# PE warm-up matmuls, earlier first-tile starts, paired gate batches in the mixed rounds, and a re-split output tail

A Trainium2 kernel in raw Bass, reviewed for correctness before it was run.

## The reference

~~~python
import math, functools
import jax, jax.numpy as jnp
from jax import lax
import numpy as np
D_MODEL = 2048
BATCH = 1
SEQ = 256
DEPTH = 1
DEC_BATCH = 8
DEC_SEQ = 1
PAST_LEN = 2048
PAGE_SIZE = 128
CONV_WIDTH = D_MODEL // 2
RET_WIDTH = D_MODEL - CONV_WIDTH
RET_HEADS = 8
RET_HEAD_DIM = RET_WIDTH // RET_HEADS
CONV_K = 3
RET_CHUNK = 128
ROPE_BASE = 10000.0
IN_WIDTH = 3 * CONV_WIDTH + 4 * RET_WIDTH
PEER_HEADS = 8
PEER_NKEYS = 128
PEER_N = PEER_NKEYS * PEER_NKEYS
PEER_QDIM = 256
PEER_HALF = PEER_QDIM // 2
PEER_TOPK = 16
PEER_TOKEN_BLOCK = 128
EPS = 1e-6
GN_EPS = 1e-5
kernel_name = "hymba_conv_retention_peer_step"
def rmsnorm(x, g):
    xf = x.astype(jnp.float32)
    y = xf * lax.rsqrt(jnp.mean(xf * xf, axis=-1, keepdims=True) + EPS) * g.astype(jnp.float32)
    return y.astype(x.dtype)
def rotary(x, pos):
    half = x.shape[-1] // 2
    inv = ROPE_BASE ** (-jnp.arange(half, dtype=jnp.float32) / half)
    ang = pos.astype(jnp.float32)[:, None] * inv[None, :]
    cos = jnp.cos(ang)[None, :, None, :]
    sin = jnp.sin(ang)[None, :, None, :]
    x1, x2 = x[..., :half], x[..., half:]
    return jnp.concatenate([x1 * cos - x2 * sin, x1 * sin + x2 * cos], axis=-1)
def retention(q, k, v, s0):
    b, t, nh, d = q.shape
    c = math.gcd(t, RET_CHUNK)
    n = t // c
    log_g = jnp.log(1.0 - 2.0 ** (-5.0 - jnp.arange(nh, dtype=jnp.float32)))
    i = jnp.arange(c, dtype=jnp.float32)
    diff = i[:, None] - i[None, :]
    decay = jnp.where(diff[None] >= 0, jnp.exp(jnp.maximum(diff, 0.0)[None] * log_g[:, None, None]), 0.0)
    xi = jnp.exp((i[:, None] + 1.0) * log_g[None, :])
    zeta = jnp.exp((c - 1.0 - i[:, None]) * log_g[None, :])
    g_c = jnp.exp(c * log_g)
    def to_chunks(a):
        return a.reshape(b, n, c, nh, d).transpose(1, 0, 2, 3, 4)
    def step(s, blk):
        qc, kc, vc = blk
        sc = jnp.einsum('bnhd,bmhd->bhnm', qc, kc) * decay[None]
        o_in = jnp.einsum('bhnm,bmhe->bnhe', sc, vc)
        o_cross = jnp.einsum('bnhd,bhde->bnhe', qc, s) * xi[None, :, :, None]
        s_new = g_c[None, :, None, None] * s + jnp.einsum('bmhd,bmhe->bhde', kc * zeta[None, :, :, None], vc)
        return s_new, o_in + o_cross
    s_fin, out = lax.scan(step, s0, (to_chunks(q), to_chunks(k), to_chunks(v)))
    out = out.transpose(1, 0, 2, 3, 4).reshape(b, t, nh, d)
    return out, s_fin
def mixer(h, conv_buf, ret_state, pos, w_in, conv_w, ret_gn_g, ret_gn_b, w_out):
    b, t, _ = h.shape
    proj = jnp.einsum('btd,de->bte', h, w_in)
    cuts = [CONV_WIDTH, 2 * CONV_WIDTH, 3 * CONV_WIDTH,
            3 * CONV_WIDTH + RET_WIDTH, 3 * CONV_WIDTH + 2 * RET_WIDTH, 3 * CONV_WIDTH + 3 * RET_WIDTH]
    bg, cg, hc, q, k, v, g = jnp.split(proj, cuts, axis=-1)
    u = cg * hc
    full = jnp.concatenate([conv_buf.astype(u.dtype), u], axis=1)
    conv_out = sum([full[:, j:j + t] * conv_w[j] for j in range(CONV_K)])
    y_conv = bg * conv_out
    new_buf = full[:, t:]
    qh = rotary(q.reshape(b, t, RET_HEADS, RET_HEAD_DIM).astype(jnp.float32), pos)
    kh = rotary(k.reshape(b, t, RET_HEADS, RET_HEAD_DIM).astype(jnp.float32), pos) * (RET_HEAD_DIM ** -0.5)
    vh = v.reshape(b, t, RET_HEADS, RET_HEAD_DIM).astype(jnp.float32)
    o, s_new = retention(qh, kh, vh, ret_state.astype(jnp.float32))
    mu = jnp.mean(o, axis=-1, keepdims=True)
    var = jnp.mean(jnp.square(o - mu), axis=-1, keepdims=True)
    o = ((o - mu) * lax.rsqrt(var + GN_EPS)).reshape(b, t, RET_WIDTH)
    o = o * ret_gn_g.astype(jnp.float32) + ret_gn_b.astype(jnp.float32)
    y_ret = (jax.nn.silu(g.astype(jnp.float32)) * o).astype(h.dtype)
    y = jnp.concatenate([y_conv, y_ret], axis=-1)
    out = jnp.einsum('bte,ed->btd', y, w_out)
    return out, new_buf.astype(conv_buf.dtype), s_new.astype(ret_state.dtype)
def peer(h, w_q, sub_keys, u_tab, v_tab):
    b, t, d = h.shape
    nt = b * t
    blk = math.gcd(nt, PEER_TOKEN_BLOCK)
    xb_all = h.reshape(nt // blk, blk, d)
    def block(xb):
        q = jnp.einsum('td,de->te', xb, w_q).reshape(blk, PEER_HEADS, 2, PEER_HALF).astype(jnp.float32)
        sc = jnp.einsum('thcd,hckd->thck', q, sub_keys.astype(jnp.float32))
        v1, i1 = lax.top_k(sc[:, :, 0], PEER_TOPK)
        v2, i2 = lax.top_k(sc[:, :, 1], PEER_TOPK)
        cand = (v1[..., :, None] + v2[..., None, :]).reshape(blk, PEER_HEADS, PEER_TOPK * PEER_TOPK)
        cidx = (i1[..., :, None] * PEER_NKEYS + i2[..., None, :]).reshape(blk, PEER_HEADS, PEER_TOPK * PEER_TOPK)
        best, pos = lax.top_k(cand, PEER_TOPK)
        idx = jnp.take_along_axis(cidx, pos, axis=-1)
        gate = jax.nn.softmax(best, axis=-1)
        u = u_tab[idx]
        act = jax.nn.gelu(jnp.einsum('td,thkd->thk', xb, u).astype(jnp.float32), approximate=False)
        w = (gate * act).astype(xb.dtype)
        return jnp.einsum('thk,thkd->td', w, v_tab[idx])
    return lax.map(block, xb_all).reshape(b, t, d)
def trunk(x, conv_bufs, ret_states, pos, norm_mix_g, w_in, conv_w, ret_gn_g, ret_gn_b, w_out,
          norm_ffn_g, peer_w_q, peer_sub_keys, peer_u, peer_v, norm_final_g):
    new_conv, new_ret = [], []
    for l in range(DEPTH):
        mix, cb, rs = mixer(rmsnorm(x, norm_mix_g[l]), conv_bufs[l], ret_states[l], pos,
                            w_in[l], conv_w[l], ret_gn_g[l], ret_gn_b[l], w_out[l])
        x = x + mix
        x = x + peer(rmsnorm(x, norm_ffn_g[l]), peer_w_q[l], peer_sub_keys[l], peer_u[l], peer_v[l])
        new_conv.append(cb)
        new_ret.append(rs)
    return rmsnorm(x, norm_final_g), jnp.stack(new_conv), jnp.stack(new_ret)
def setup_inputs(seed: int = 0) -> dict:
    key = jax.random.key(seed)
    ks = jax.random.split(key, 16)
    f32 = jnp.float32
    nrm = lambda k, s, sc: jax.random.normal(k, s, f32) * sc
    return {
        'x_prompt': nrm(ks[0], (BATCH, SEQ, D_MODEL), 1.0),
        'x_sample': nrm(ks[1], (DEC_BATCH, DEC_SEQ, D_MODEL), 1.0),
        'state_conv': nrm(ks[2], (DEPTH, DEC_BATCH, CONV_K - 1, CONV_WIDTH), 1.0),
        'state_ret': nrm(ks[3], (DEPTH, DEC_BATCH, RET_HEADS, RET_HEAD_DIM, RET_HEAD_DIM), 1.0),
        'norm_mix_g': 1.0 + nrm(ks[4], (DEPTH, D_MODEL), 0.02),
        'w_in': nrm(ks[5], (DEPTH, D_MODEL, IN_WIDTH), D_MODEL ** -0.5),
        'conv_w': nrm(ks[6], (DEPTH, CONV_K, CONV_WIDTH), CONV_K ** -0.5),
        'ret_gn_g': 1.0 + nrm(ks[7], (DEPTH, RET_WIDTH), 0.02),
        'ret_gn_b': nrm(ks[8], (DEPTH, RET_WIDTH), 0.02),
        'w_out': nrm(ks[9], (DEPTH, D_MODEL, D_MODEL), D_MODEL ** -0.5),
        'norm_ffn_g': 1.0 + nrm(ks[10], (DEPTH, D_MODEL), 0.02),
        'peer_w_q': nrm(ks[11], (DEPTH, D_MODEL, PEER_HEADS * PEER_QDIM), D_MODEL ** -0.5),
        'peer_sub_keys': nrm(ks[12], (DEPTH, PEER_HEADS, 2, PEER_NKEYS, PEER_HALF), PEER_HALF ** -0.5),
        'peer_u': nrm(ks[13], (DEPTH, PEER_N, D_MODEL), D_MODEL ** -0.5),
        'peer_v': nrm(ks[14], (DEPTH, PEER_N, D_MODEL), PEER_HEADS ** -0.5),
        'norm_final_g': 1.0 + nrm(ks[15], (D_MODEL,), 0.02),
    }
def reference(x_prompt, x_sample, state_conv, state_ret, norm_mix_g, w_in, conv_w, ret_gn_g, ret_gn_b,
              w_out, norm_ffn_g, peer_w_q, peer_sub_keys, peer_u, peer_v, norm_final_g):
    weights = (norm_mix_g, w_in, conv_w, ret_gn_g, ret_gn_b, w_out, norm_ffn_g,
               peer_w_q, peer_sub_keys, peer_u, peer_v, norm_final_g)
    p_conv0 = jnp.zeros((DEPTH, BATCH, CONV_K - 1, CONV_WIDTH), state_conv.dtype)
    p_ret0 = jnp.zeros((DEPTH, BATCH, RET_HEADS, RET_HEAD_DIM, RET_HEAD_DIM), state_ret.dtype)
    pos_p = jnp.arange(SEQ, dtype=jnp.int32)
    y_prompt, prompt_state_conv, prompt_state_ret = trunk(x_prompt, p_conv0, p_ret0, pos_p, *weights)
    pos_s = PAST_LEN + jnp.arange(DEC_SEQ, dtype=jnp.int32)
    y_sample, sample_state_conv, sample_state_ret = trunk(x_sample, state_conv, state_ret, pos_s, *weights)
    return (y_prompt, y_sample, prompt_state_conv, prompt_state_ret, sample_state_conv, sample_state_ret)
_drawn_inputs = setup_inputs
def setup_inputs(seed=0):
    import zlib
    import numpy as np
    out = dict(_drawn_inputs(seed))
    spreads = {}
    factors = {'ret_gn_g': 11.877, 'ret_gn_b': 12.096, 'norm_final_g': 20.664, 'norm_ffn_g': 12.939}
    for name, (base, spread) in spreads.items():
        noise = np.random.default_rng([zlib.crc32(name.encode()), seed]).standard_normal(out[name].shape)
        drawn = base * np.exp(spread * noise) if base else spread * noise
        out[name] = __import__('jax').numpy.asarray(drawn.astype(out[name].dtype))
    for name, factor in factors.items():
        out[name] = (out[name] * factor).astype(out[name].dtype)
    return out
~~~

## The kernel before

This version passed the check below.

Parts that the change does not touch are left out, as marked.

~~~python
from contextlib import ExitStack, contextmanager
import numpy as np
import concourse.bass as bass
from concourse import mybir
F32 = mybir.dt.float32
F32R = mybir.dt.float32r
U32 = mybir.dt.uint32
BF16 = mybir.dt.bfloat16
ALU = mybir.AluOpType
ACT = mybir.ActivationFunctionType
AX = mybir.AxisListType
P = 128
D = 2048
NPROMPT, NSAMPLE = 256, 8
T = NPROMPT + NSAMPLE
CH = D // P
HEADS = 8
HD = 128
PAST = 2048
NK, TOPK = 128, 16
SETS = 2 * HEADS
PICKS = HEADS * TOPK
EPS, GN_EPS = 1e-6, 1e-5
HALF = 8
HCOLS = HALF * P
RING = 4
BANKS = 4
SQ_RING = 4
FINAL = ((0, 4), (4, 4), (8, 4), (12, 2), (14, 1), (15, 1))
GROUP = 8
GROUPS = NK // GROUP
SPAN = 64
GB = 8
BATCHES = T // GB
STAGED = 3
BLOCKS = BATCHES // STAGED
QUAD = 4
QUADS = SPAN // QUAD
PARTS = 3
LEAD = 7
MIXED = GROUPS - LEAD
assert GROUPS * GROUP == 2 * SPAN and BATCHES * GB == T and BLOCKS * STAGED == BATCHES and GROUP == 2 * QUAD
T_HEADS, T_CONV, T_OUT, T_Q = 4 * HEADS, 3 * HEADS, CH, SETS
W_CONV = T_HEADS
W_OUT = W_CONV + T_CONV
W_Q = W_OUT + T_OUT
W_U0 = W_Q + T_Q
W_MAIN = W_U0 + GROUP
TILES_ROUND = 2 * GROUP
TILES = W_MAIN + (GROUPS - 1) * TILES_ROUND + GROUP
OUTS_ROUND = GROUP + CH
C_LEAD = W_U0
C_MAIN = C_LEAD + LEAD * GROUP
C_TAIL = C_MAIN + MIXED * TILES_ROUND
assert C_TAIL + (GROUPS - MIXED) * GROUP == TILES
assert W_CONV == BANKS * HEADS and W_CONV % (2 * BANKS) == 0
FREED_U0 = (T_HEADS + T_CONV) // BANKS
FREED_MAIN = FREED_U0 + LEAD * GROUP // BANKS
FREED_TAIL = FREED_MAIN + MIXED * OUTS_ROUND // BANKS
CONST_LOADS = 7
LEAD_TILES = LEAD * GROUP
ROUTE_AT = 32
ROUTE = ((LEAD + 1) * GROUP - ROUTE_AT) * T
BATCH_AT = 31
LEAD_BATCHES, ROUND_BATCHES = {}, {}
def place_batches():
    n = 0
    for k in range(BATCH_AT, LEAD_TILES):
        many = min(1 + (k - BATCH_AT) % 2, BATCHES - n)
        LEAD_BATCHES[k] = tuple(range(n, n + many))
        n += many
    assert n == BATCHES
    for g in range(1, MIXED):
        for k in (1, 4, 6, 9, 12, 14):
            if n < 2 * BATCHES:
                ROUND_BATCHES[g, k] = (n,)
                n += 1
    assert n == 2 * BATCHES and max(ROUND_BATCHES)[0] < GROUPS // 2 - 1
place_batches()
EXP_AT = 15
TURN_AT = 27
RECTS = ((0, 1, 16), (1, 3, 8), (4, 4, 3), (8, 8, 1))
NCAND = sum(na * nb for _, na, nb in RECTS)
ROW_LENGTHS = [nb for _, na, nb in RECTS for _ in range(na)]
ROW_STARTS = [sum(ROW_LENGTHS[:a]) for a in range(TOPK)]
TOK = ((0, 128), (128, 128), (256, 8))
ROWS = ((P, slice(0, 2)), (NSAMPLE, slice(2, 3)))
CHUNK_ORDER = [HEADS * part + h for h in range(HEADS) for part in (5, 4, 3, 6)] + \
              [HEADS * part + j for j in range(HEADS) for part in (2, 1, 0)]
CONSTS = {}
def layout_consts():
# ... lines 92 to 98 left out
NCONST = layout_consts()
KEEP = CONSTS["cosq"][0]
# ... lines 101 to 146 left out
def build(nc, halves, xT, conv_state, ret_state, norm_mix, conv_w, gn_g, gn_b, norm_ffn, keysT, norm_fin,
          consts, out_yT, out_conv, out_pret, out_sret):
    with ExitStack() as ctx:
        def sb(name, shape, dt=F32, scope=ctx):
            return scope.enter_context(nc.sbuf_tensor(name, shape, dt))
        def sem(name):
            return ctx.enter_context(nc.semaphore(name))
# ... lines 154 to 225 left out
        values = nc.dram_tensor("values", (P, NSAMPLE), F32).ap()
        gates = nc.dram_tensor("gates", (2 * QUADS, P, BLOCKS, QUAD, STAGED * GB), F32).ap()
# ... lines 228 to 281 left out
        gate_rest = carve(1, T)
        bank = [ctx.enter_context(nc.psum_tensor(f"bank{b}", [P, 512], F32)) for b in range(8)]
        ones, ident, iota = (keep[:, CONSTS[n][0]:sum(CONSTS[n])] for n in ("ones", "ident", "iota"))
        def table(name):
            a, n = CONSTS[name]
            return tables[:, a - KEEP:a - KEEP + n]
        raw_full = [sem(f"raw_full{s}") for s in range(RING)]
        hi_done = sem("hi_done")
        lo_done = sem("lo_done")
        half_used = sem("half_used")
        bank_free = [sem(f"bank_free{b}") for b in range(BANKS)]
        keep_in = sem("keep_in")
        consts_in = sem("consts_in")
        gain_in = sem("gain_in")
        warm_set = sem("warm_set")
        xh_ready = sem("xh_ready")
        x2_ready = sem("x2_ready")
        x2h_ready = sem("x2h_ready")
        r_turned = sem("r_turned")
        r_tok_ready = sem("r_tok_ready")
        silu_done = sem("silu_done")
        x_in = [sem(f"x_in{c}") for c in range(4)]
        keys_in = sem("keys_in")
        sq_ready = sem("sq_ready")
        sq_used = sem("sq_used")
        sq_summed = sem("sq_summed")
        sum_done = sem("sum_done")
        ms_ready = sem("ms_ready")
        root_ready = sem("root_ready")
        norm_ready = sem("norm_ready")
        swap_ready = sem("swap_ready")
# ... lines 313 to 346 left out
        gate_exp = sem("gate_exp")
        picks_ready = sem("picks_ready")
        picks_turned = sem("picks_turned")
        gb_ready = sem("gb_ready")
        gb_used = sem("gb_used")
        gb_out = sem("gb_out")
        gates_stored = [sem(f"gates_stored{i}") for i in range(2)]
        first_gates = [sem(f"first_gates{i}") for i in range(2)]
        gates_in = [sem(f"gates_in{i}") for i in range(2)]
        gt_ready = sem("gt_ready")
        wh_ready = sem("wh_ready")
        w_ready = sem("w_ready")
        y_scaled = sem("y_scaled")
        y_out = sem("y_out")
        stored = sem("stored")
        conv_stored = sem("conv_stored")
        dve_step = sem("dve_step")
        block = ctx.enter_context(nc.Block())
        def steps_of(h):
            if not isinstance(h, int):
                return True, True, True
            return h < HEADS, 1 <= h <= HEADS, h >= 2
        def y_turn(c):
            return {HEADS - 1: HEADS, HEADS: HEADS - 1}.get(c, c)
        def loads_tiles(h):
            return not isinstance(h, int) or h <= HEADS
        def tokens_of(b):
            return bass.ds(b * GB, GB)
        def slot_of(g, k):
            return bass.ds((g % LEAD) * GROUP + k, 1)
        def stage_of(b):
            return b % 2 if b < BLOCKS else 0
        def stored_of(b, i):
            return sum(stage_of(n) == i for n in range(b))
        def wait_gates(eng, half):
            for i in range(2):
                eng.wait_ge(gates_stored[i], 16 * stored_of((half + 1) * BLOCKS, i))
        def expanded(buf):
            if buf is None:
                return wexp_hi, wexp_lo
            return xhi[:, buf * GROUP:(buf + 1) * GROUP], xlo[:, buf * GROUP:(buf + 1) * GROUP]
        def u_tile(g):
            return W_U0 if isinstance(g, int) and g == 0 else W_MAIN + (g - 1) * TILES_ROUND
        def v_tile(g):
            last = isinstance(g, int) and g == GROUPS - 1
            return W_MAIN + g * TILES_ROUND + (0 if last else GROUP)
        @block.sync
        def _(sp):
            def x_block(c):
                sp.dma_start(acc[:, 4 * c:4 * c + 4, :], xT[:, 4 * c:4 * c + 4, :]).then_inc(x_in[c], 16)
            def first_half(s):
                sp.dma_start(raw[:, s], halves[s]).then_inc(raw_full[s], 16)
            sp.dma_start(gains[:, 0, :], norm_mix).then_inc(gain_in, 16)
            x_block(0)
            first_half(0)
# ... lines 402 to 405 left out
            first_half(2)
            sp.dma_start(keep[:], consts[:, 0:KEEP]).then_inc(keep_in, 16)
            first_half(3)
            def fetch(n, at):
                for s in range(RING):
                    sp.wait_ge(lo_done, n + s - (RING - 1))
                    sp.dma_start(raw[:, s], halves[at + s]).then_inc(raw_full[s], 16)
            turns = 2 * GROUP // RING
            with sp.Fori(1, 2 * (C_LEAD + GROUP) // RING) as r:
                fetch(r * RING, r * RING)
            with sp.Fori(1, LEAD) as g:
                for i in range(turns):
                    fetch(2 * (C_LEAD + g * GROUP) + i * RING, 2 * u_tile(g) + i * RING)
            with sp.Fori(0, MIXED) as g:
                n = 2 * (C_MAIN + g * TILES_ROUND)
                for i in range(turns):
                    fetch(n + i * RING, 2 * u_tile(g + LEAD) + i * RING)
                for i in range(turns):
                    fetch(n + 2 * GROUP + i * RING, 2 * v_tile(g) + i * RING)
            with sp.Fori(MIXED, GROUPS - 1) as g:
                for i in range(turns):
                    fetch(2 * (C_TAIL + (g - MIXED) * GROUP) + i * RING, 2 * v_tile(g) + i * RING)
            g = GROUPS - 1
            for i in range(turns):
                fetch(2 * (C_TAIL + (g - MIXED) * GROUP) + i * RING, 2 * v_tile(g) + i * RING)
            for b, (c, n) in enumerate(FINAL):
                sp.wait_ge(y_out, b + 1)
                sp.dma_start(out_yT[:, c:c + n, :], acc[:, c:c + n, :]).then_inc(stored, 16)
            sp.wait_ge(stored, len(FINAL) * 16)
            sp.wait_ge(conv_stored, 16)
            sp.wait_ge(st_stored, 32 * HEADS)
        @block.gpsimd
        def _(pool):
            pool.wait_ge(x_in[3], 16)
            pool.dma_start(tables[:], consts[:, KEEP:NCONST]).then_inc(consts_in, 16)
            for i, g in ((1, norm_ffn), (2, norm_fin)):
                pool.dma_start(gains[:, i, :], g).then_inc(consts_in, 16)
            pool.dma_start(gn[:, 0, :], gn_g).then_inc(consts_in, 16)
            pool.dma_start(gn[:, 1, :], gn_b).then_inc(consts_in, 16)
            pool.dma_start(cw[:], conv_w).then_inc(consts_in, 16)
            pool.dma_start(sconv[:], conv_state).then_inc(consts_in, 16)
            sret = ret_state.rearrange("b h d e -> h d b e")
            sret_out = out_sret.rearrange("b h d e -> h d b e")
            pool.dma_start(s_old[:], sret[0]).then_inc(s_in, 16)
# ... lines 450 to 493 left out
        def _(act):
            def hi_half(r, off):
                s = off % RING
                act.wait_ge(raw_full[s], 16 * (r + off // RING + 1))
                if not (isinstance(r, int) and RING * r + off < RING):
                    act.wait_ge(half_used, RING * r + off - (RING - 1))
                nc.scalar.copy(whi[:, s], raw[:, s]).then_inc(hi_done, 1)
            def ahead(r, k):
                hi_half(r, 2 * k + 2)
                hi_half(r, 2 * k + 3)
            def tile_done(r, k):
                act.wait_ge(half_used, RING * r + 2 * k + 2)
            def squares_of(c, n, src):
                if not (isinstance(n, int) and n < CH + 2):
                    act.wait_ge(sq_used, n - 1)
                nc.scalar.activation(pair[:, c % 2], src, ACT.Square).then_inc(sq_ready, 1)
            def root(n):
                act.wait_ge(ms_ready, n - 1)
# ... lines 512 to 518 left out
            def state_parts(p):
                for sem_, of, need, done in ((snew_ready, s_new, 0, s_part1), (s_rest1, s_rest, 1, s_part2)):
                    for t in range(2):
                        act.wait_ge(sem_, 2 * p + t + 1)
                        some = slice(4 * t, 4 * t + 4)
                        nc.scalar.copy(s_parts[:, need, some], of[:, some]).then_inc(done, 1)
            def swap(k):
                nc.scalar.copy(swapped[0:64, k - 1], bank[k][64:128, 0:T])
# ... lines 527 to 541 left out
            def first_squares():
                hi_half(0, 2)
                hi_half(0, 3)
                for c in range(CH):
                    if c >= SQ_RING + 2:
                        act.wait_ge(sq_used, c - SQ_RING + 1)
                    place = squares[:, c % SQ_RING] if c > 1 else pair[:, c]
                    nc.scalar.activation(place, acc[:, c, :], ACT.Square).then_inc(sq_ready, 1)
                    if c == HALF - 1:
                        hi_half(0, 4)
# ... lines 552 to 629 left out
            def query_tiles(i):
                for k in range(4):
# ... lines 632 to 641 left out
                    act.wait_ge(x2_ready, i * 4 + k + 1)
                    nc.scalar.copy(xhi[:, bass.ds(i * 4 + k, 1), :], pair[:, k % 2].unsqueeze(1)).then_inc(x2h_ready, 1)
            query_tiles(0)
            with act.Fori(1, SETS // 4) as i:
# ... lines 646 to 677 left out
            def weigh_hi(g, j, freed, buf):
                for k in (2 * j, 2 * j + 1):
                    if k == 0:
                        act.wait_ge(half_used, freed)
                    act.wait_ge(gt_ready, g * GROUP + k + 1)
                    nc.scalar.copy(expanded(buf)[0][:, k:k + 1], hid[:, slot_of(g, k)]).then_inc(wh_ready, 1)
                if j % 2 and g + 1 < GROUPS:
                    fetch_gates(g + 1, j // 2)
            def rounds(g):
                r = C_MAIN // 2 + g * (TILES_ROUND // 2)
                for k in range(TILES_ROUND):
                    ahead(r, k)
                    for m in ROUND_BATCHES.get((g, k - 1), ()):
                        stage_out(m)
                    if k < QUAD:
                        weigh_hi(g, k, RING * r, None)
                    elif g == MIXED - 1 and GROUP <= k < GROUP + QUAD:
                        weigh_hi(g + 1, k - GROUP, RING * r + 2 * GROUP, 0)
                    if 0 < k <= GROUP:
# ... lines 697 to 704 left out
            for g in range(MIXED):
                rounds(g)
            for g in range(MIXED, GROUPS - 1):
                v_round(g, (g - MIXED) % 2)
            load_root(2)
            r = C_TAIL // 2 + (GROUPS - 1 - MIXED) * (GROUP // 2)
            for c in range(CH):
                if c % 2 == 0 and c // 2 < GROUP - 1:
                    ahead(r, c // 2)
                act.wait_ge(bank_free[c % BANKS],
                            FREED_TAIL + (GROUPS - 1 - MIXED) * (CH // BANKS) + c // BANKS + 1)
                squares_of(c, 2 * CH + c, acc[:, c, :])
                nc.scalar.activation(acc[:, c, :], acc[:, c, :], ACT.Identity, scale=gains[:, 2, c:c + 1])\
                    .then_inc(y_scaled, 1)
            root_of_sum(3)
        @block.tensor
        def _(pe):
            def half(r, off, out, mh, ml, start, stop, waits=()):
                s = off % RING
                pe.wait_ge(lo_done, RING * r + off + 1)
                for c in range(HALF):
                    for sem_, need in (waits[c] if c in waits else ()):
                        pe.wait_ge(sem_, need)
                    nc.tensor.matmul(out, whi[:, s, c], mh[c], start=start and c == 0, stop=False)
                    nc.tensor.matmul(out, whi[:, s, c], ml[c], start=False, stop=False)
                    mm = nc.tensor.matmul(out, wlo[:, s, c], mh[c], start=False, stop=stop and c == HALF - 1)
                mm.then_inc(half_used, 1)
            def out_free(o4, off):
                if o4 is None or isinstance(o4, int) and BANKS * o4 + off < BANKS:
                    return
                pe.wait_ge(bank_free[off % BANKS], o4 + off // BANKS)
            def tile(r, k, o4, off, hi_, lo_, waits=({}, {}), between=None):
                out_free(o4, off)
                b = bank[off % BANKS][:, 0:T]
                half(r, 2 * k, b, [hi_[:, c, :] for c in range(HALF)], [lo_[:, c, :] for c in range(HALF)],
                     True, False, waits[0])
                if between:
                    between()
                half(r, 2 * k + 1, b, [hi_[:, HALF + c, :] for c in range(HALF)],
                     [lo_[:, HALF + c, :] for c in range(HALF)], False, True, waits[1])
            def sum_over_partitions(n):
                if n == 1:
                    pe.wait_ge(keep_in, 16)
                pe.wait_ge(sq_used, n * CH - (n == 3))
                parts = {1: (pair[:, 0], pair[:, 1]), 2: (total,), 3: (total, pair[:, 1])}[n]
                for i, part in enumerate(parts):
                    if n == 3 and i:
                        pe.wait_ge(sq_ready, 3 * CH)
                    mm = nc.tensor.matmul(bank[7][:, 0:T], ones, part, start=i == 0, stop=i == len(parts) - 1)
                mm.then_inc(sum_done, 1)
            def norm_waits(base):
                return tuple({c: [(norm_ready, base + (s * HALF + c) // 2 + 1)] for c in range(0, HALF, 2)}
                             for s in range(2))
            def turn(p):
                pe.wait_ge(bank_free[0], p + 1)
                pe.wait_ge(rot_ready, 2 * p + 2)
                for t in range(2):
                    nc.tensor.transpose(bank[4][:, t * P:(t + 1) * P], vT[:, t * P:(t + 1) * P], ident)
                for t in range(2):
                    nc.tensor.transpose(bank[5][:, t * P:(t + 1) * P], kT[:, t * P:(t + 1) * P], ident)
                for t in range(2):
                    mm = nc.tensor.matmul(bank[6][:, t * P:(t + 1) * P], kT[:, t * P:(t + 1) * P],
                                          qT[:, t * P:(t + 1) * P], start=True, stop=True)
                mm.then_inc(turned, 1)
            def states(p):
                if not (isinstance(p, int) and p == 0):
# ... lines 771 to 773 left out
                for t in range(2):
                    mm = nc.tensor.matmul(bank[7][:, t * P:(t + 1) * P], k_tok[:, t], v_tok[:, t],
                                          start=True, stop=True)
                mm.then_inc(st_done, 1)
            def outputs(p):
                pe.wait_ge(s1_ready, p + 1)
                nc.tensor.matmul(bank[6][:, 0:P], v_tok[:, 0], scored[:, 0], start=True, stop=True)
                nc.tensor.matmul(bank[6][:, P:2 * P], v_tok[:, 1], scored[:, 1], start=True, stop=False)
                nc.tensor.matmul(bank[6][:, P:2 * P], state1[:], qx[:], start=False, stop=True)
                pe.wait_ge(q_parts_ready, p + 1)
                pe.wait_ge(s_parts_ready, 2 * p + 2)
                for b in range(NSAMPLE):
                    at = NPROMPT + PARTS * b
                    for n in range(PARTS):
                        mm = nc.tensor.matmul(bank[6][:, at:at + PARTS], s_parts[:, n, b], q_parts[:, b],
                                              start=n == 0, stop=n == PARTS - 1)
                mm.then_inc(o_done, 1)
            def mean(p):
                pe.wait_ge(o_ready, p + 1)
                pe.wait_ge(os_ready, p + 1)
                nc.tensor.matmul(bank[7][:, 0:T], ones, oT[:], start=True, stop=True).then_inc(mean_done, 1)
            def variance(p):
                pe.wait_ge(dsq_ready, p + 1)
                nc.tensor.matmul(bank[7][:, 0:T], ones, gnorm[:], start=True, stop=True).then_inc(var_done, 1)
            def head(h):
                r, first = h * 2, isinstance(h, int) and h == 0
                tiles, att, _ = steps_of(h)
                for k, part in enumerate((turn, states, outputs, mean)):
                    if att:
                        part(h - 1)
                    if tiles:
                        tile(r, k, h, k, xghi, xglo, norm_waits(0) if first and k == 0 else ({}, {}),
                             (lambda: sum_over_partitions(1)) if first and k == 2 else None)
                    elif loads_tiles(h):
                        tile(W_CONV // 2, k, W_CONV // BANKS, k, xghi, xglo)
                if att:
                    variance(h - 1)
            for h in range(2):
                head(h)
            with pe.Fori(2, HEADS) as h:
                head(h)
            head(HEADS)
            for k in range(BANKS, T_CONV):
                tile(W_CONV // 2, k, W_CONV // BANKS, k, xghi, xglo)
            def out_tiles(i):
                first = isinstance(i, int) and i == 0
                for k in range(4):
                    w = ({}, {})
                    if first and k == 0:
                        w = tuple({c: [(y_ready, y_turn(s * HALF + c) + 1)] for c in range(HALF)} for s in range(2))
                    if not first:
                        pe.wait_ge(x1_ready, i * 4 + k - 3)
                    tile(W_OUT // 2 + i * 2, k, FREED_U0 if first else None, k, xhi, xlo, w)
            out_tiles(0)
            with pe.Fori(1, CH // 4) as i:
                out_tiles(i)
            def score(j, b):
                pe.wait_ge(q_ready, j + 1)
                if not isinstance(j, int) or j >= 2:
                    pe.wait_ge(sc_ready, j - 1)
                for t, (t0, n) in enumerate(TOK):
                    mm = nc.tensor.matmul(bank[4 + b][0:n, t * NK:(t + 1) * NK], qs[:, b, t0:t0 + n],
                                          keys_sb[:, j, :], start=True, stop=True)
                mm.then_inc(sc_done, 1)
            def query_tiles(i):
                first = isinstance(i, int) and i == 0
                for k in range(4):
                    w = norm_waits(CH // 2) if first and k == 0 else ({}, {})
                    if first:
                        pe.wait_ge(x1_ready, CH - BANKS + k + 1)
                    else:
                        pe.wait_ge(q_ready, i * 4 + k - 3)
                    b = bank[k][:, 0:T]
# ... lines 847 to 851 left out
                    else:
                        if first and k == 1:
                            pe.wait_ge(x2_ready, 1)
                            for t, (t0, n) in enumerate(TOK):
                                mm = nc.tensor.matmul(bank[7][0:n, t:t + 1], rstd[:, t0:t0 + n], ident[:, 0:1],
                                                      start=True, stop=True)
                            mm.then_inc(r_turned, 1)
                            pe.wait_ge(keys_in, 32)
                        score(i * 4 + k - 1, (k - 1) % 2)
# ... lines 861 to 866 left out
            def batch(n, e):
# ... lines 868 to 870 left out
                for t in range(GB):
                    o = bank[4 + e][:, t * SPAN:(t + 1) * SPAN]
                    for part in range(PARTS):
                        mm = nc.tensor.matmul(o, onehot2[:, e, t], gated1[:, e, part, t],
                                              start=part == 0, stop=part == PARTS - 1)
                mm.then_inc(gb_used, 1)
            for k in range(GROUP):
                if k < BANKS:
# ... lines 879 to 894 left out
            for b, src in ((4, pick1), (5, pick2), (6, pgate)):
                for t, (t0, n) in enumerate(TOK):
                    flat = src[:, t].rearrange("p h k -> p (h k)")
                    mm = nc.tensor.transpose(bank[b][:, t0:t0 + n], flat[0:n], ident[0:n, 0:n])
            mm.then_inc(picks_turned, 1)
            for n in range(TURN_AT, LEAD_TILES):
                lead_tile(n // GROUP, n % GROUP)
                for m in LEAD_BATCHES.get(n, ()):
                    batch(m, m % 2)
            def v_tiles(r, k0, o4, off0, g, buf, hook):
                w_hi, w_lo = expanded(buf)
                for k in range(GROUP):
                    for s in range(2):
                        off = off0 + 2 * k + s
                        out_free(o4, off)
                        w = {0: [(w_ready, (g + 1) * GROUP)]} if k == 0 and s == 0 else {}
                        half(r, 2 * (k0 + k) + s, bank[off % BANKS][:, 0:T], [w_hi[:, c] for c in range(GROUP)],
                             [w_lo[:, c] for c in range(GROUP)], True, True, w)
                    hook(k0 + k)
            def rounds(g):
                r = C_MAIN // 2 + g * (TILES_ROUND // 2)
                o4 = FREED_MAIN + g * (OUTS_ROUND // BANKS)
                def hook(k):
                    for m in ROUND_BATCHES.get((g, k), ()):
                        batch(m, m % 2)
                for k in range(GROUP):
                    tile(r, k, o4, k, xhi, xlo)
                    hook(k)
                v_tiles(r, GROUP, o4, GROUP, g, None, hook)
            def v_round(g, buf):
                v_tiles(C_TAIL // 2 + (g - MIXED) * (GROUP // 2), 0, FREED_TAIL + (g - MIXED) * (CH // BANKS), 0, g, buf,
                        lambda k: None)
            for g in range(MIXED):
                rounds(g)
            for g in range(MIXED, GROUPS):
                v_round(g, (g - MIXED) % 2)
            sum_over_partitions(3)
        @block.vector
        def _(dve):
            v = nc.vector
            ch = Chain(dve, dve_step)
            v.memset(warm[:, 0:1], 1.0).then_inc(warm_set, 1)
            def lo_half(r, off):
                s = off % RING
                dve.wait_ge(hi_done, RING * r + off + 1)
                v.tensor_tensor(wlo[:, s], raw[:, s], whi[:, s].bitcast(F32), ALU.subtract).then_inc(lo_done, 1)
            def ahead(r, k):
                lo_half(r, 2 * k + 2)
                lo_half(r, 2 * k + 3)
            def tile_done(r, k):
                dve.wait_ge(half_used, RING * r + 2 * k + 2)
            def mean_square(scale, eps, src, need):
                for s_, n_ in need:
                    dve.wait_ge(s_, n_)
                v.tensor_scalar(meansq, src, scale, eps, ALU.mult, ALU.add).then_inc(ms_ready, 1)
            def reciprocal_root(n, out=rstd, mean=meansq, scale=1.0):
                dve.wait_ge(root_ready, n)
                ch.did(v.scalar_tensor_tensor(out=newton, in0=rstd, scalar=-0.5 * scale, in1=mean, op0=ALU.mult, op1=ALU.mult))
# ... lines 953 to 957 left out
            def times_gains_low(i, c):
                dve.wait_ge(xh_ready, i * CH + c + 1)
                ins = v.scalar_tensor_tensor(out=xglo[:, c, :], in0=acc[:, c, :], scalar=gains[:, i, c:c + 1],
                                             in1=xghi[:, c, :].bitcast(F32), op0=ALU.mult, op1=ALU.subtract)
                if c % 2:
                    ins.then_inc(norm_ready, 1)
            for c in range(CH):
# ... lines 965 to 967 left out
                if c == 11:
                    lo_half(0, 1)
            def add_square(c, n, of):
                dve.wait_ge(sq_ready, n + 1)
                if c == 0:
                    v.tensor_scalar(total, of, EPS * D / P, None, ALU.add).then_inc(sq_used, 1)
                else:
                    dve.wait_ge(sq_used, n)
                    v.tensor_tensor(total, total, of, ALU.add).then_inc(sq_used, 1)
            def first_norm():
                for c in range(2, CH, 2):
# ... lines 979 to 985 left out
                    else:
                        v.tensor_tensor(pair[:], pair[:], two, ALU.add).then_inc(sq_used, 2)
                    if c == HALF - 2:
                        lo_half(0, 4)
# ... lines 990 to 1062 left out
            def normed(p):
                reciprocal_root(p + 2)
                if not (isinstance(p, int) and p == 0):
                    dve.wait_ge(y_ready, y_turn(p) if isinstance(p, int) else p)
                ch.did(v.tensor_tensor(yv[:], dev[:], rstd, ALU.mult))
                ch.wait()
# ... lines 1069 to 1079 left out
            def gates_out(p):
                dve.wait_ge(half_used, RING * (p * 2) + 2 * BANKS)
                v.tensor_tensor(gate_raw[:], bank[3][:, 0:T], rx[:], ALU.mult).then_inc(bank_free[3], 1)
            def head(h):
# ... lines 1084 to 1122 left out
            def split_y(c):
# ... lines 1124 to 1126 left out
                v.tensor_tensor(xlo[:, bass.ds(c, 1), :], yv[:].unsqueeze(1),
                                xhi[:, bass.ds(c, 1), :].bitcast(F32), ALU.subtract).then_inc(y_ready, 1)
            for h in range(2):
                head(h)
# ... lines 1131 to 1184 left out
            for c in range(CH):
                ahead(W_OUT // 2, c)
                tile_done(W_OUT // 2, c)
                v.tensor_tensor(acc[:, c, :], bank[c % BANKS][:, 0:T], acc[:, c, :], ALU.add).then_inc(x1_ready, 1)
                if c:
                    add_square(c - 1, CH + c - 1, pair[:, (c - 1) % 2])
# ... lines 1191 to 1442 left out
            def weigh(g, j, buf):
                if j < QUAD:
                    for k in (2 * j, 2 * j + 1):
                        if k % QUAD == 0:
                            if g:
                                dve.wait_ge(gates_in[k // QUAD], 16 * g)
                            else:
                                dve.wait_ge(first_gates[k // QUAD], 16)
                        one = hid[:, slot_of(g, k)].rearrange("p a t -> p (a t)").rearrange("p (b t) -> p b t", b=BLOCKS)
                        v.tensor_tensor(one, one, here[:, k // QUAD, :, k % QUAD], ALU.mult).then_inc(gt_ready, 1)
                if 0 < j <= QUAD:
                    hi, lo = expanded(buf)
                    for k in (2 * j - 2, 2 * j - 1):
                        dve.wait_ge(wh_ready, g * GROUP + k + 1)
                        v.tensor_tensor(lo[:, k:k + 1], hid[:, slot_of(g, k)], hi[:, k:k + 1].bitcast(F32),
                                        ALU.subtract).then_inc(w_ready, 1)
            def add_out(r, k, off, j):
                dve.wait_ge(half_used, RING * r + 2 * k + j % 2 + 1)
                v.tensor_tensor(acc[:, j, :], bank[off % BANKS][:, 0:T], acc[:, j, :], ALU.add)\
                    .then_inc(bank_free[off % BANKS], 1)
            def add_tile(r, k):
                for j in (2 * (k - GROUP), 2 * (k - GROUP) + 1):
                    add_out(r, k, GROUP + j, j)
            def add_pair(r, k):
                for j in (2 * k, 2 * k + 1):
                    add_out(r, k, j, j)
            def rounds(g):
                r = C_MAIN // 2 + g * (TILES_ROUND // 2)
                if g == 0 or g >= LEAD:
                    hidden(FREED_MAIN + g * (OUTS_ROUND // BANKS))
                for k in range(TILES_ROUND):
                    ahead(r, k)
                    if k < GROUP:
                        weigh(g, k, None)
                    else:
                        if g == MIXED - 1:
                            weigh(g + 1, k - GROUP, 0)
                        if k > GROUP:
                            add_tile(r, k - 1)
                    for m in ROUND_BATCHES.get((g, k + 1), ()):
                        batch_in(m)
                add_tile(r, TILES_ROUND - 1)
            def v_round(g, buf):
                r = C_TAIL // 2 + (g - MIXED) * (GROUP // 2)
                if g == MIXED:
                    hidden(FREED_TAIL)
                for k in range(GROUP):
                    ahead(r, k)
                    weigh(g + 1, k, 1 - buf)
                    if k:
                        add_pair(r, k - 1)
                add_pair(r, GROUP - 1)
            for g in range(MIXED):
                rounds(g)
            for g in range(MIXED, GROUPS - 1):
                v_round(g, (g - MIXED) % 2)
            r = C_TAIL // 2 + (GROUPS - 1 - MIXED) * (GROUP // 2)
            for k in range(GROUP):
                if k < GROUP - 1:
                    ahead(r, k)
                for j in (2 * k, 2 * k + 1):
                    add_out(r, k, j, j)
                    if j:
                        add_square(j - 1, 2 * CH + j - 1, pair[:, (j - 1) % 2])
            reciprocal_root(HEADS + 3, rstd, bank[7][:, 0:T], 1.0 / D)
            dve.wait_ge(y_scaled, CH)
            for c, n in FINAL:
                part = acc[:, c:c + n, :]
                v.tensor_tensor(part, part, rstd.unsqueeze(1).to_broadcast([P, n, T]), ALU.mult).then_inc(y_out, 1)
def kernel(x_prompt, x_sample, state_conv, state_ret, norm_mix_g, w_in, conv_w, ret_gn_g, ret_gn_b, w_out,
           norm_ffn_g, peer_w_q, peer_sub_keys, peer_u, peer_v, norm_final_g):
    import concourse.bacc as bacc
    from concourse.bass_utils import run_bass_kernel_spmd
    a = np.asarray
    f = np.float32
    def tiles_of(w, order):
        n_in, n_out = w.shape
        return w.reshape(n_in // P, P, n_out // P, P)[order].transpose(2, 1, 0, 3)
# ... lines 1521 to 1524 left out
    vv = a(peer_v)[0].reshape(GROUPS, GROUP, P, GROUP, 2, P).transpose(0, 3, 2, 4, 1, 5)
    halves = np.empty((2 * TILES, P, HALF, P), f)
    def put(tile, block):
        n = block.shape[0]
        halves[2 * tile:2 * (tile + n)].reshape(n, 2, P, HALF, P)[:] = \
            block.reshape(n, P, 2, HALF, P).transpose(0, 2, 1, 3, 4)
    put(0, win[CHUNK_ORDER])
    put(W_OUT, wout)
# ... lines 1533 to 1558 left out
    args = [nc.dram_tensor(n, x.shape, F32, kind="ExternalInput").ap() for n, x in arrays.items()]
    outs = (("yT", (P, CH, T)), ("conv_new", (P, HEADS, 2 + 2 * NSAMPLE)), ("ret_prompt", (HEADS, HD, HD)),
            ("ret_sample", (NSAMPLE, HEADS, HD, HD)))
    args += [nc.dram_tensor(n, s, F32, kind="ExternalOutput").ap() for n, s in outs]
# ... lines 1563 to 1571 left out
~~~

## The change

The revision trims idle time at both ends of the kernel and in the middle rounds. Zero matmuls keep TensorE busy while the first loads arrive, and one half of each of the two opening tiles starts on the high halves of the weights before the low halves are ready. In the mixed rounds the gate batches are still prepared one at a time but run on TensorE in pairs. At the end, one square is summed before the last output add, the first output pieces are smaller, and their stores alternate between the SP and ACT queues.

~~~diff
--- before.py
+++ after.py
@@ -25,9 +25,10 @@
 HCOLS = HALF * P
 RING = 4
 BANKS = 4
 SQ_RING = 4
-FINAL = ((0, 4), (4, 4), (8, 4), (12, 2), (14, 1), (15, 1))
+FINAL = ((0, 1), (1, 1), (2, 2), (4, 4), (8, 4), (12, 4))
+IDLE_MATMULS = 46
 GROUP = 8
 GROUPS = NK // GROUP
 SPAN = 64
 GB = 8
@@ -62,8 +63,9 @@
 ROUTE_AT = 32
 ROUTE = ((LEAD + 1) * GROUP - ROUTE_AT) * T
 BATCH_AT = 31
 LEAD_BATCHES, ROUND_BATCHES = {}, {}
+ROUND_PREPARED = {}
 def place_batches():
     n = 0
     for k in range(BATCH_AT, LEAD_TILES):
         many = min(1 + (k - BATCH_AT) % 2, BATCHES - n)
@@ -72,9 +74,12 @@
     assert n == BATCHES
     for g in range(1, MIXED):
         for k in (1, 4, 6, 9, 12, 14):
             if n < 2 * BATCHES:
-                ROUND_BATCHES[g, k] = (n,)
+                ROUND_PREPARED[g, k] = (n,)
+                odd = (n - BATCHES) % 2
+                if odd or n + 1 == 2 * BATCHES:
+                    ROUND_BATCHES[g, k] = tuple(range(n - odd, n + 1))
                 n += 1
     assert n == 2 * BATCHES and max(ROUND_BATCHES)[0] < GROUPS // 2 - 1
 place_batches()
 EXP_AT = 15
@@ -293,8 +298,9 @@
         keep_in = sem("keep_in")
         consts_in = sem("consts_in")
         gain_in = sem("gain_in")
         warm_set = sem("warm_set")
+        zeros_set = sem("zeros_set")
         xh_ready = sem("xh_ready")
         x2_ready = sem("x2_ready")
         x2h_ready = sem("x2h_ready")
         r_turned = sem("r_turned")
@@ -358,8 +364,9 @@
         w_ready = sem("w_ready")
         y_scaled = sem("y_scaled")
         y_out = sem("y_out")
         stored = sem("stored")
+        stored2 = sem("stored2")
         conv_stored = sem("conv_stored")
         dve_step = sem("dve_step")
         block = ctx.enter_context(nc.Block())
         def steps_of(h):
@@ -427,12 +434,14 @@
                     fetch(2 * (C_TAIL + (g - MIXED) * GROUP) + i * RING, 2 * v_tile(g) + i * RING)
             g = GROUPS - 1
             for i in range(turns):
                 fetch(2 * (C_TAIL + (g - MIXED) * GROUP) + i * RING, 2 * v_tile(g) + i * RING)
-            for b, (c, n) in enumerate(FINAL):
+            for b in range(0, len(FINAL), 2):
+                c, n = FINAL[b]
                 sp.wait_ge(y_out, b + 1)
                 sp.dma_start(out_yT[:, c:c + n, :], acc[:, c:c + n, :]).then_inc(stored, 16)
-            sp.wait_ge(stored, len(FINAL) * 16)
+            sp.wait_ge(stored, 16 * len(range(0, len(FINAL), 2)))
+            sp.wait_ge(stored2, 16 * len(range(1, len(FINAL), 2)))
             sp.wait_ge(conv_stored, 16)
             sp.wait_ge(st_stored, 32 * HEADS)
         @block.gpsimd
         def _(pool):
@@ -716,8 +725,12 @@
                 squares_of(c, 2 * CH + c, acc[:, c, :])
                 nc.scalar.activation(acc[:, c, :], acc[:, c, :], ACT.Identity, scale=gains[:, 2, c:c + 1])\
                     .then_inc(y_scaled, 1)
             root_of_sum(3)
+            for b in range(1, len(FINAL), 2):
+                c, n = FINAL[b]
+                act.wait_ge(y_out, b + 1)
+                act.dma_start(out_yT[:, c:c + n, :], acc[:, c:c + n, :]).then_inc(stored2, 16)
         @block.tensor
         def _(pe):
             def half(r, off, out, mh, ml, start, stop, waits=()):
                 s = off % RING
@@ -728,8 +741,31 @@
                     nc.tensor.matmul(out, whi[:, s, c], mh[c], start=start and c == 0, stop=False)
                     nc.tensor.matmul(out, whi[:, s, c], ml[c], start=False, stop=False)
                     mm = nc.tensor.matmul(out, wlo[:, s, c], mh[c], start=False, stop=stop and c == HALF - 1)
                 mm.then_inc(half_used, 1)
+            def half_low_last(r, off, out, mh, ml, start, stop, waits):
+                s = off % RING
+                pe.wait_ge(hi_done, RING * r + off + 1)
+                for c in range(HALF):
+                    for sem_, need in (waits[c] if c in waits else ()):
+                        pe.wait_ge(sem_, need)
+                    nc.tensor.matmul(out, whi[:, s, c], mh[c], start=start and c == 0, stop=False)
+                    nc.tensor.matmul(out, whi[:, s, c], ml[c], start=False, stop=False)
+                pe.wait_ge(lo_done, RING * r + off + 1)
+                for c in range(HALF):
+                    mm = nc.tensor.matmul(out, wlo[:, s, c], mh[c], start=False, stop=stop and c == HALF - 1)
+                mm.then_inc(half_used, 1)
+            def first_tile():
+                hs = [[x[:, n * HALF + c, :] for c in range(HALF)] for n in range(2) for x in (xghi, xglo)]
+                waits = norm_waits(0)
+                b = bank[0][:, 0:T]
+                half(0, 0, b, hs[0], hs[1], True, False, waits[0])
+                half_low_last(0, 1, b, hs[2], hs[3], False, True, waits[1])
+            def second_tile():
+                hs = [[x[:, n * HALF + c, :] for c in range(HALF)] for n in range(2) for x in (xghi, xglo)]
+                b = bank[1][:, 0:T]
+                half_low_last(0, 2, b, hs[0], hs[1], True, False, {})
+                half(0, 3, b, hs[2], hs[3], False, True)
             def out_free(o4, off):
                 if o4 is None or isinstance(o4, int) and BANKS * o4 + off < BANKS:
                     return
                 pe.wait_ge(bank_free[off % BANKS], o4 + off // BANKS)
@@ -800,15 +836,21 @@
                 tiles, att, _ = steps_of(h)
                 for k, part in enumerate((turn, states, outputs, mean)):
                     if att:
                         part(h - 1)
-                    if tiles:
-                        tile(r, k, h, k, xghi, xglo, norm_waits(0) if first and k == 0 else ({}, {}),
-                             (lambda: sum_over_partitions(1)) if first and k == 2 else None)
+                    if first and k == 0:
+                        first_tile()
+                    elif first and k == 1:
+                        second_tile()
+                    elif tiles:
+                        tile(r, k, h, k, xghi, xglo, between=(lambda: sum_over_partitions(1)) if first and k == 2 else None)
                     elif loads_tiles(h):
                         tile(W_CONV // 2, k, W_CONV // BANKS, k, xghi, xglo)
                 if att:
                     variance(h - 1)
+            pe.wait_ge(zeros_set, 1)
+            for _ in range(IDLE_MATMULS):
+                nc.tensor.matmul(bank[7][:, 0:T], xhi[:, 0, 0:P], xhi[:, 0], start=True, stop=True)
             for h in range(2):
                 head(h)
             with pe.Fori(2, HEADS) as h:
                 head(h)
@@ -933,8 +975,9 @@
         def _(dve):
             v = nc.vector
             ch = Chain(dve, dve_step)
             v.memset(warm[:, 0:1], 1.0).then_inc(warm_set, 1)
+            v.memset(xhi[:, 0].bitcast(F32), 0.0).then_inc(zeros_set, 1)
             def lo_half(r, off):
                 s = off % RING
                 dve.wait_ge(hi_done, RING * r + off + 1)
                 v.tensor_tensor(wlo[:, s], raw[:, s], whi[:, s].bitcast(F32), ALU.subtract).then_inc(lo_done, 1)
@@ -1478,9 +1521,9 @@
                         if g == MIXED - 1:
                             weigh(g + 1, k - GROUP, 0)
                         if k > GROUP:
                             add_tile(r, k - 1)
-                    for m in ROUND_BATCHES.get((g, k + 1), ()):
+                    for m in ROUND_PREPARED.get((g, k + 1), ()):
                         batch_in(m)
                 add_tile(r, TILES_ROUND - 1)
             def v_round(g, buf):
                 r = C_TAIL // 2 + (g - MIXED) * (GROUP // 2)
@@ -1500,10 +1543,12 @@
             for k in range(GROUP):
                 if k < GROUP - 1:
                     ahead(r, k)
                 for j in (2 * k, 2 * k + 1):
+                    if j == CH - 1:
+                        add_square(j - 1, 2 * CH + j - 1, pair[:, (j - 1) % 2])
                     add_out(r, k, j, j)
-                    if j:
+                    if 0 < j < CH - 1:
                         add_square(j - 1, 2 * CH + j - 1, pair[:, (j - 1) % 2])
             reciprocal_root(HEADS + 3, rstd, bank[7][:, 0:T], 1.0 / D)
             dve.wait_ge(y_scaled, CH)
             for c, n in FINAL:
~~~

## The check

The check is the build for the chip, then a run in the instruction-level simulator with its race detector on. The run must end, and the outputs must be finite and agree with the reference within bounds. The ways it can end:

A. it passes
B. a data race: two accesses to the same memory (SBUF, PSUM or DRAM) that nothing orders, a PSUM bank conflict among them
C. a semaphore race: a wait that different increments can meet, or an increment or clear that is not ordered with a wait and can change what the wait sees
D. deadlock or hang: instructions wait on each other for ever, whether the build finds the cycle, the simulator stops, or the run times out
E. NaN or inf turns up in an output or on the way
F. wrong values: finite, but they differ from the reference by more than the check allows
G. a read of memory that was never written or still holds another tile's data, or an access out of bounds
H. the build refuses the kernel: no space, an operand or instruction that the hardware rules do not allow, or a check of the builder such as low-precision accumulation
I. the chip stops the program with an error

## The review, before the run

**Warm-up matmuls.**
- `v.memset(xhi[:, 0].bitcast(F32), 0.0).then_inc(zeros_set, 1)` precedes `pe.wait_ge(zeros_set, 1)`, so the reads are initialised.
- The output is `bank[7][:, 0:T]`, 264 fp32 columns, which fits one bank.
- The next visible writer of bank 7 is `sum_over_partitions(1)`, also on PE and later in program order, with its own `start`. Nothing reads the zeros.
- The later writer of `xhi[:, 0]` is the y split. It depends on head results that PE produces after the warm-up, so that overwrite is ordered.
- Two points rest on lines not shown. `xhi` must not share bytes with an early buffer such as `squares`. The build must also accept an fp32 memset feeding what appears to be an fp32r operand, since the other visible writers use the tensor's own dtype. This is the place that deserves the least trust.

**First two tiles.**
- `hs` comes out as high/low for chunks 0–7, then high/low for chunks 8–15. That matches `half(0, 0)` with `hs[0], hs[1]` and half 1 with `hs[2], hs[3]`.
- `half_low_last` waits `hi_done` ≥ off+1 before reading `whi`, and `lo_done` ≥ off+1 before reading `wlo`.
- `half_used` rises only after both waits. It therefore still proves that DVE has read `whi`, and ring reuse through `half_used` stays sound.
- Half 1 carries `norm_waits(0)[1]` in its first loop, so the low loop finds all chunks ready.
- Flags: tile 0 starts in half 0 and stops on the last low matmul of half 1. Tile 1 starts at c == 0 of half 2 and stops in half 3.
- Skipping `out_free` is right, because offsets 0 and 1 were exempt for h = 0.

**Paired batches.**
- n runs from 33 to 65, six per round, so no pair crosses a round. Round 1 gives (33,34) at k=4, (35,36) at 9 and (37,38) at 14. Round 6 gives (63,64) at 4 and (65,) at 6. All 33 run once, in order.
- The two members use opposite `m % 2`, hence different operand buffers and different banks, 4 and 5.
- DVE prepares 33 at k=0 and 34 at k=3, both before PE's `hook(4)`. Batch 35 is prepared at k=5 in the buffer of 33, which PE consumes at `hook(4)`. Tile 4 needs low halves 8 and 9, issued by DVE at k=3, so no cycle forms.
- Batch 37 is prepared at k=11 and needs 35, consumed at `hook(9)`. Batch 39 is prepared at k=0 of the next round and needs 37, consumed at `hook(14)`.
- ACT stages at k−1 from the same dictionary, so 33 and 34 leave the banks at k=5, before `hook(9)`.
- Pair (35,36) straddles staging blocks 11 and 12, both in stage 0. ACT may stall there on the store of block 11. The store depends on the copy of 35, which comes earlier on ACT, so this looks like a delay rather than a deadlock. The store's issuer is not visible.

**Final squares.**
- Squares 0–13 are summed after adds 1–14; square 14 is summed before `add_out` for j = 15.
- Square 14 needs the bank release from add 14 and `sq_used` ≥ 45, both earlier. PE's last half does not need either.
- `sq_used` ends at 47, which meets `n * CH - (n == 3)`. `pair[:, 1]` is reused for square 15 only after `sq_used` ≥ 46.

**Output stores.**
- `FINAL` covers 1+1+2+4+4+4 = 16 chunks.
- SP stores entries 0, 2, 4 and ACT stores 1, 3, 5, each after `y_out` ≥ b+1. Each semaphore totals 48, and SP waits for both totals.
- ACT reaches its `y_out` waits only after `root_of_sum(3)`, so DVE is not starved.
- The two queues write disjoint DRAM ranges.

**Numerics.** Only the summation order inside two tiles changes.

Chances: A 80%, B 4%, C 1%, D 4%, E 1%, F 2%, G 1%, H 6%, I 1%.

Forecast: A.

## The result

The version passed the check. It also gave the right result on a Trainium2 chip.

## An earlier try

An earlier version of this change failed with a data race:

~~~text
RaceCondition: Single-core race (core 0)
READ(gated1) without proper synchronization with prior op WRITE(gated1) which is DVE instruction #2040, but this READ is only synchronized with DVE instructions through #2037.
Prior Instruction I-25251 : DVE TensorTensor wait:S[dve_step]>=404 out=[dt.bfloat16@gated1_set+1536:[[3072, 128], [1, 512]]] in=[dt.bfloat16@onehot1_set:[[512, 128], [1, 512]], dt.bfloat16@stats_set+512:[[1584, 128], [2, 8], [0, 32], [1, 2]]] op=AluOpType.mult 
Current Instruction I-16837 :  PE Matmult wait:S[gb_out]>=62 out=[dt.float32@bank5_set:[[512, 128], [1, 64]]] in=[dt.bfloat16@gated1_set+1536:[[3072, 128], [1, 64]], dt.bfloat16@onehot2_set+1024:[[2048, 128], [1, 128]]] start_tensor_calc=True stop_tensor_calc=False tile_size=(128, 128) tile_position=(0, 0) 
~~~

From that version to this one:

~~~diff
--- before.py
+++ after.py
@@ -70,22 +70,21 @@
     for k in range(BATCH_AT, LEAD_TILES):
         many = min(1 + (k - BATCH_AT) % 2, BATCHES - n)
         LEAD_BATCHES[k] = tuple(range(n, n + many))
         n += many
     assert n == BATCHES
     for g in range(1, MIXED):
         for k in (1, 4, 6, 9, 12, 14):
             if n < 2 * BATCHES:
                 ROUND_PREPARED[g, k] = (n,)
-                if n % 2 == BATCHES % 2 and n + 1 < 2 * BATCHES:
-                    first = n
-                else:
-                    ROUND_BATCHES[g, k] = tuple(range(first, n + 1))
+                odd = (n - BATCHES) % 2
+                if odd or n + 1 == 2 * BATCHES:
+                    ROUND_BATCHES[g, k] = tuple(range(n - odd, n + 1))
                 n += 1
     assert n == 2 * BATCHES and max(ROUND_BATCHES)[0] < GROUPS // 2 - 1
 place_batches()
 EXP_AT = 15
 TURN_AT = 27
 RECTS = ((0, 1, 16), (1, 3, 8), (4, 4, 3), (8, 8, 1))
 NCAND = sum(na * nb for _, na, nb in RECTS)
 ROW_LENGTHS = [nb for _, na, nb in RECTS for _ in range(na)]
 ROW_STARTS = [sum(ROW_LENGTHS[:a]) for a in range(TOPK)]
~~~

## Which parts matter

Each of these was run through the same check:

- the change without its part at lines 804 to 811 (from `if tiles:`) of the kernel before: passed the check

## Why

**Batch pairs in the mixed rounds.** The earlier try decides this place. `T` is 264 and `GB` is 8, so `BATCHES` is 33 and the rounds place n = 33 to 65, six per round. That makes 16 pairs and one batch left over.

The earlier code opened a pair with `if n % 2 == BATCHES % 2 and n + 1 < 2 * BATCHES: first = n`. At n = 65 the second condition is false, so the else branch ran with `first` still 63. Entry (6, 4) held (63, 64), and entry (6, 6) held (63, 64, 65). TensorE was told to run 63 and 64 twice.

The printed race fits this. Its operand is `gated1` at offset 1536, and its output is in bank 5. From `gated1[:, e, part, t]`, that is slot e = 1, part 0, t = 0, the first matmul of an odd batch. DVE had filled that slot again for a later odd batch, and 65 follows 63 there. A repeat of 63 waits only for counts that its first run already met, so nothing orders it after the new write. The wait `gb_out>=62` agrees with batch 63 if batch m waits for m − 1, but the lines inside `batch` are left out, so naming 63 as the reader and 65 as the writer is inference.

The final version uses `odd = (n - BATCHES) % 2` and `range(n - odd, n + 1)`. At n = 65, `odd` is 0 and the entry is (65,) alone. Each batch now runs once on PE, and once in ACT's `stage_out`, which reads the same dictionary. The assertion `n == 2 * BATCHES` held in both versions. It counts placements, not what the tuples contain.

**Early start of the first two tiles.** `half_low_last` waits for `hi_done` before its `whi` matmuls and for `lo_done` before its `wlo` matmuls. `half_used` rises after both, so ACT's ring wait still proves that DVE has finished reading `whi`. `start` is true once per bank: in half 0 for tile 0, in half 2 for tile 1. Had half 1 also started, its first matmul would have cleared the bank's written-bits and dropped half 0's sum, by the rule on the Trainium skill's page "PSUM — Partial Sum Buffer" (not run). The run with the old `tile` call put back here also passed, so the early start is not needed for correctness.

**Warm-up.** `zeros_set` orders the memset of `xhi[:, 0]` before the idle matmuls. The next visible writer of bank 7 is `sum_over_partitions(1)`, on the same engine and with its own `start`. Without the wait, nothing would order the matmuls after the memset, and they could read memory not yet written (not run).

**Last squares.** At j = 15 DVE sums square 14 before the last add. That square needs the add of chunk 14 and `sq_used` ≥ 45, which is reached at j = 13. The narrower `if 0 < j < CH - 1` is essential. With the old `if j:` kept, square 14 would have been added twice (not run).

**Stores.** `FINAL` covers 16 chunks. SP sends entries 0, 2 and 4, and ACT sends 1, 3 and 5, each after `y_out` ≥ b + 1. Each semaphore ends at 48, and SP waits for both.

**Not settled.** The passing run shows that the `xhi` operand was accepted and that the left-out lines hold. It does not isolate the warm-up, the square order or the store split, because none of them was run alone.

## On a chip

This version also gave the right result on a Trainium2 chip, so correctness there rests on that run. Neither run shows whether the change is faster: the Trainium skill's page "DMA: Bandwidth & Descriptors" says that stores issued from two engines share the same 16 DMA engines and save only issue time, and the benefit of the warm-up depends on a clock gate whose window runs freely ("TensorE: Matmul & The Clock Gate"). What the earlier try would have done on a chip was not run.

## The review in hindsight

The review was right, and the deciding step was the count carried to the end of the table: "Round 6 gives (63,64) at 4 and (65,) at 6. All 33 run once, in order." That last entry is exactly where the earlier try held (63, 64, 65) and raced. A check of round 1 alone would have looked the same in both versions.

It also followed the bank release through ACT's `stage_out` and the reuse of the odd batches' operand slot (35 after 33, 37 after 35); the slot reuse is the ordering that the printed race shows broken.

It gave the least trust to the `xhi` memset and to storage lines not shown. That was fair for lines that could not be read, and the passing run answers them. The earlier try shows that the odd batch out at the end of the pairing is where this change had in fact gone wrong, and there the review had made the full count.

## What to carry to other kernels

When single items are grouped into pairs, list the last group by hand, above all when the total is odd. A variable left from the previous group can silently repeat work. A repeated consumer passes its old semaphore waits at once and can read a double-buffered slot that the producer is filling, or has filled, again. An assertion on the number of items placed does not catch this; check that the groups, joined together, name every item exactly once.
